# A change to a kernel

A Trainium2 kernel in raw Bass. Each change is traced through the code before it is run; then its result is given, and at the end why.

## The inputs

From the reference program:

~~~python
D_MODEL = 1024
BATCH = 1
SEQ = 256
DEPTH = 2
SC_GROUPS = 8
SC_WIDTH = 512
SC_WIDTH_CONV = 3
CF_GROUPS = 8
CF_WIDTH = 512
CF_WIDTH_CONV = 31
EV_IN = 3 * SC_WIDTH + 2 * CF_WIDTH
EV_OUT_IN = SC_WIDTH + CF_WIDTH
LRU_HEADS = 8
LRU_WIDTH = 512
LRU_BLOCK = LRU_WIDTH // LRU_HEADS
LRU_CONV = 4
LRU_C = 8.0
DIL_PATTERNS = ((128, 1), (512, 4), (2048, 16))
N_DIL_GROUPS = len(DIL_PATTERNS)
DIL_HEADS = 4
DIL_HEAD_DIM = 64
DIL_OUT = DIL_HEADS * DIL_HEAD_DIM
DIL_QKV = N_DIL_GROUPS * DIL_OUT
ATTN_BLOCK = 128
OD_IN = 2 * LRU_WIDTH + 3 * DIL_QKV
OD_OUT_IN = LRU_WIDTH + DIL_OUT
D_FF = 2816
FFN_CONV = 3
N_EVEN = (DEPTH + 1) // 2
N_ODD = DEPTH // 2
EPS = 1e-6
MIX_WIDTH = D_MODEL
POOL_WIDTH = MIX_WIDTH // 2
POOL_WINDOWS = (2, 4, 8, 16)
POOL_GROUPS = len(POOL_WINDOWS)
POOL_GC = POOL_WIDTH // POOL_GROUPS
N_HEADS = 4
QK_NOPE = 128
QK_ROPE = 64
V_HEAD = 128
QK_HEAD = QK_NOPE + QK_ROPE
MLA_WIDTH = N_HEADS * V_HEAD
Q_LORA = 384
KV_LORA = 256
Q_BLOCK = 128
def setup_inputs(seed=0):
    out = dict(first_inputs(seed))
    for name, value in second_inputs(seed + 1).items():
        if name != "x":
            out[name + "_2"] = value
    return out
def setup_inputs(seed=0):
    import zlib
    import numpy as np
    out = dict(_drawn_inputs(seed))
    spreads = {}
    factors = {'ev_cf_conv_b': 4.728,
     'ev_cf_ln_b': 8.0,
     'od_lru_conv_b': 3.863,
     'od_lru_ba': 32.679,
     'od_lru_bx': 8.0,
     'od_q_norm_g': 8.0,
     'od_k_norm_g': 8.0,
     'ffn_conv_b': 8.0,
     'ada_b_2': 6.86,
     'ffn1_norm_2': 8.0,
     'mix_norm_2': 6.043,
     'pool_scale_2': 6.293,
     'q_a_norm_2': 8.0,
     'kv_a_norm_2': 8.0,
     'ffn2_norm_2': 8.0}
    for name, (base, spread) in spreads.items():
        noise = np.random.default_rng([zlib.crc32(name.encode()), seed]).standard_normal(out[name].shape)
        drawn = base * np.exp(spread * noise) if base else spread * noise
        out[name] = __import__('jax').numpy.asarray(drawn.astype(out[name].dtype))
    for name, factor in factors.items():
        out[name] = (out[name] * factor).astype(out[name].dtype)
    return out
~~~

## The kernel

This version passes the check below. Parts that the changes do not touch are left out, as marked.

~~~python
from contextlib import ExitStack
import concourse.bass as bass
from concourse import mybir
F32 = mybir.dt.float32
F32R = mybir.dt.float32r
BF16 = mybir.dt.bfloat16
I32 = mybir.dt.int32
ALU = mybir.AluOpType
ACT = mybir.ActivationFunctionType
AX = mybir.AxisListType
P = 128
D = 1024
S = 256
KD = D // P
# ... lines 15 to 19 left out
NB = S // P
RAW = 3
SPL = 3
UNIT = 2048
ADA_RING = 4
N_ADA = 18
# ... lines 26 to 30 left out
def param_rows():
    r = []
    for l in range(2):
        r.append((f"mixn{l}", "mix_norm_g", (l,), 8))
        r.append((f"ffnn{l}", "ffn_norm_g", (l,), 8))
    r.append(("scw", "ev_sc_conv_w", (0,), 12))
    r.append(("cfb", "ev_cf_conv_b", (0,), 4))
    r.append(("lng", "ev_cf_ln_g", (0,), 4))
    r.append(("lnb", "ev_cf_ln_b", (0,), 4))
    r.append(("lcw", "od_lru_conv_w", (0,), 16))
    r.append(("lcb", "od_lru_conv_b", (0,), 4))
    r.append(("lba", "od_lru_ba", (0,), 4))
    r.append(("lbx", "od_lru_bx", (0,), 4))
    r.append(("lam", "od_lru_lam", (0,), 4))
    r.append(("c", "c_2", (), 8))
    r.append(("qng", "od_q_norm_g", (0,), 1))
    r.append(("kng", "od_k_norm_g", (0,), 1))
    r.append(("cfw", "ev_cf_conv_w", (0,), 124))
    for l in range(2):
        r.append((f"fcw{l}", "ffn_conv_w", (l,), 66))
        r.append((f"fcb{l}", "ffn_conv_b", (l,), 22))
    for l in range(2):
        r.append((f"adab{l}", "ada_b_2", (l,), 72))
    for l in range(2):
        r.append((f"n1{l}", "ffn1_norm_2", (l,), 8))
        r.append((f"n2{l}", "mix_norm_2", (l,), 8))
        r.append((f"n3{l}", "ffn2_norm_2", (l,), 8))
        r.append((f"ps{l}", "pool_scale_2", (l,), 4))
        r.append((f"qa{l}", "q_a_norm_2", (l,), 3))
        r.append((f"kva{l}", "kv_a_norm_2", (l,), 2))
    r.append(("fin", "final_norm_2", (), 8))
    return r
# ... lines 63 to 74 left out
        free[g] -= e[3]
    return cols, len(free), [P - f for f in free]
PCOL, NPG, PG_ROWS = place_params()
# ... lines 78 to 89 stand in the diff
    def put(name, v):
        a, n = CONST[name]
        c[:v.shape[0], a:a + n] = v.reshape(v.shape[0], n)
    put("ident", np.eye(P, dtype=np.float32))
    q = np.arange(P)[:, None]
    k = np.arange(2 * P)[None, :]
# ... lines 96 to 116 left out
    for g in range(4):
        w = 2 ** (g + 1)
        e[:, g] = (w / np.minimum(np.arange(16) + 1, w)).astype(np.float32)
    put("edge", e)
    inv = (np.float32(1.0) / np.power(np.float32(10000.0), np.arange(0, 64, 2, dtype=np.float32) / np.float32(64))).astype(np.float32)
    put("freq", np.tile(inv, 4)[:, None])
    pk = np.zeros((P, 7), np.float32)
# ... lines 124 to 130 stand in the diff
        self.eng, self.sem, self.n = eng, sem, 0
    def mark(self, ins):
        ins.then_inc(self.sem, 1)
        self.n += 1
        return self.n
    def wait(self, n):
        self.eng.wait_ge(self.sem, n)
    def link(self, ins):
        self.wait(self.mark(ins))
# ... lines 140 to 147 left out
U0, NUNITS = stream()
FFNS = ["ffn0", "ffn1", "fa0", "fb0", "fa1", "fb1"]
UNIT_SIZE = {}
for _l in range(2):
    UNIT_SIZE[U0[f"w_in{_l}"] + 2] = KD * 192
    UNIT_SIZE[U0[f"q_b{_l}"]] = UNIT_SIZE[U0[f"q_b{_l}"] + 1] = 3 * 384
# ... lines 154 to 160 stand in the diff
for _name, _k in ([("mix0", 4), ("y_ev", 4), ("ffn0", 4), ("mix1", 4), ("y_od", 3), ("ffn1", 4)]
                  + [(f"{_s}{_l}", _k) for _l in range(2) for _s, _k in
                     (("fa", 4), ("w", 4), ("cqn", 1), ("yw", 4), ("fb", 4))]):
    FILL[_name] = _n
    _n += _k
NORMS = ["mix0", "ffn0", "mix1", "ffn1", "fa0", "w0", "fb0", "fa1", "w1", "fb1", "final"]
# ... lines 167 to 176 left out
N_PAR = len(param_rows()) + 2
# ... lines 178 to 187 left out
def build(nc, A, const, out):
    ctx = ExitStack()
    with ctx:
        def sb(name, shape, dt=F32):
            return ctx.enter_context(nc.sbuf_tensor(name, shape, dt))
        def sem(name):
            return ctx.enter_context(nc.semaphore(name))
        raw = sb("raw", [P, RAW, UNIT])
# ... lines 196 to 198 left out
        X = sb("X", [P, KD, S])
        HP = sb("HP", [P, KD, 2, S], F32R)
        HH, HL = HP[:, :, 0, :], HP[:, :, 1, :]
        T = sb("T", [P, KD, S])
        Z = sb("Z", [P, 6720])
        WK = sb("WK", [P, 4608])
        FX = sb("FX", [P, KD * RW], F32R)
        XH = FX[:].rearrange("p (k s) -> p k s", s=RW)
        XL = sb("XL", [P, KD, S], F32R)
        FP = [FX[:, KD * RW - 1024:], FX[:, 0:1024]]
# ... lines 209 to 214 stand in the diff
        PR = sb("PR", [P, (NPG - 1) * P + PG_ROWS[-1]])
        MOD = sb("MOD", [P, N_ADA * KD])
        CN = sb("CN", [P, NCONST])
        GM = sb("GM", [P, 6, KD])
        HG = sb("HG", [P, 4, KD])
        CA = sb("CA", [P, KD])
        SM = sb("SM", [P, 48])
        COS = sb("COS", [P, S])
        SIN = sb("SIN", [P, S])
        RT = sb("RT", [P, 512])
# ... lines 225 to 229 left out
        def bank(i, a=0, n=512, rows=slice(0, P)):
            return PS[rows, i, a:a + n]
        def banks(i, n):
            return PS[:, i:i + n, :].rearrange("p b c -> p (b c)")
        def cn(name, rows=P):
            a, n = CONST[name]
            return CN[0:rows, a:a + n]
        def pc(name, i=0, n=1):
            return PR[:, PCOL[name] + i:PCOL[name] + i + n]
        def cols(t, a, n, w=S):
            return t[:, a:a + n * w].rearrange("p (t s) -> p t s", s=w)
        def pairs(ap, w=S):
            return ap.rearrange("p (t s) -> p t s", s=w)
# ... lines 243 to 249 stand in the diff
        w_used = sem("w_used")
        ada_in = [sem(f"ada_in{i}") for i in range(ADA_RING)]
        ada_sum = sem("ada_sum")
        ada_used = sem("ada_used")
        ada_out = sem("ada_out")
        ada_rows, ada_taken = sem("ada_rows"), sem("ada_taken")
        aux_in = [sem(f"aux_in{i}") for i in range(3)]
        dv, av = sem("dv"), sem("av")
        x_ready = sem("x_ready")
        sq_ready = sem("sq_ready")
        stat, root = sem("stat"), sem("root")
        t_ready = sem("t_ready")
        hh_ready, h_ready = sem("hh_ready"), sem("h_ready")
        hr_ready, lr_ready = sem("hr_ready"), sem("lr_ready")
        acc = sem("acc")
        g_copy, g_sum = sem("g_copy"), sem("g_sum")
        u_copy, u_sum = sem("u_copy"), sem("u_sum")
        g_first = sem("g_first")
        g_tap = sem("g_tap")
        g_act = sem("g_act")
        f_ready = sem("f_ready")
        fh_ready, fl_ready = sem("fh_ready"), sem("fl_ready")
        z_out = sem("z_out")
        o_done = sem("o_done")
        events = {}
        def ev(name):
            if name not in events:
                events[name] = sem("ev_" + name)
            return events[name]
# ... lines 279 to 324 left out
        def parts_of(n):
            c = UNIT_SIZE.get(n, UNIT)
            src = raw[:, n % RAW, 0:c]
            if n - U0["q_b0"] not in (0, 1) and n - U0["q_b1"] not in (0, 1):
                return [(lambda w: w[:, n % SPL, 0:c], src)]
            src = src.rearrange("p (k h c) -> p k h c", k=3, h=2)
            def place(a, m):
                return lambda w: w[:, n % SPL, 0:c].rearrange("p (k n) -> p k n", k=3)[:, :, a:a + 2 * m].rearrange(
                    "p k (h c) -> p k h c", h=2)
            return [(place(0, HN), src[:, :, :, 0:HN]), (place(2 * HN, HR), src[:, :, :, HN:HN + HR])]
# ... lines 335 to 342 stand in the diff
                slot = raw[:, n % RAW, 0:UNIT_SIZE.get(n, UNIT)]
                sp.dma_start(view(slot), src).then_inc(raw_in[n % RAW], 16)
            def load_in(n0, w, order, width):
                w = w.rearrange("(k p) n -> p k n", p=P)
                k = w.shape[1]
                for i, pair in enumerate(order):
                    c = min(256, width - 256 * pair)
                    load(n0 + i, w[:, :, 256 * pair:256 * pair + c], lambda s: s.rearrange("p (k n) -> p k n", k=k))
            aw = A["ada_w_2"].rearrange("l (k p) n -> p l k n", p=P)
            def load_ada(step):
                g, k = divmod(step, KD)
                if step >= ADA_RING:
                    sp.wait_ge(ada_sum, step - ADA_RING + 1)
                l, v = divmod(g, N_ADA // 2)
                sp.dma_start(ada[:, step % ADA_RING], aw[:, l, k, v * D:(v + 1) * D]).then_inc(ada_in[step % ADA_RING], 16)
            def load_ffn(name, gate, up, down):
# ... lines 359 to 371 left out
                for j in range(NFB):
# ... lines 373 to 377 left out
                        tall(n0 + 4 + 3 * j, j)
                        ada_part(j, 2, 3)
# ... lines 380 to 386 stand in the diff
            load_in(U0["od_out"], A["od_w_out"][0], range(4), D)
            load_ffn("ffn1", A["ffn_w_gate"][1], A["ffn_w_up"][1], A["ffn_w_down"][1])
            for l in range(2):
                load_ffn(f"fa{l}", A["ffn1_w_gate_2"][l], A["ffn1_w_up_2"][l], A["ffn1_w_down_2"][l])
                load_in(U0[f"w_in{l}"], A["w_in_2"][l], W_ORDER, 1216)
                wq = A["w_q_b_2"][l].rearrange("(k p) n -> p k n", p=P)
# ... lines 393 to 399 left out
            for b in range(NB):
                sp.wait_ge(ev("o_sb"), 2 * (b + 1))
                sp.dma_start(out[0].rearrange("(b p) d -> b p d", p=P)[b],
                             Z[:, b * D:(b + 1) * D]).then_inc(o_done, 16)
            sp.wait_ge(o_done, 16 * NB)
        @block.gpsimd
        def _(pool):
# ... lines 407 to 410 left out
            for h in range(8):
                for W, src in ((PW, A["od_lru_wa"]), (PX, A["od_lru_wx"])):
                    s = 64 * (h % 2)
                    pool.dma_start(W[s:s + 64, h // 2, s:s + 64], src[0, h]).then_inc(aux_in[0], 16)
            pool.wait_ge(ev("lru_gates"), 4)
            pool.dma_start(PW[:], A["pool_w_2"][0].rearrange("g c d -> c g d")).then_inc(aux_in[1], 16)
            pool.wait_ge(ev("pool_full"), 1)
            pool.dma_start(PW[:], A["pool_w_2"][1].rearrange("g c d -> c g d")).then_inc(aux_in[2], 16)
        @block.tensor
        def _(pe):
            mm = pe.matmul
            H, F = (HH, HL), (FH, FL)
            def raw_unit(n, dst, shift, first=None, between=None, narrow=P):
                w = weights(n, KD)
                rows = (P, narrow)
                width = RW if shift else S
                v = 4 * NORMS.index(first) if first else 0
                for m in range(2):
                    if m and first in ADA_GAP and first[0] == "f":
                        pe.wait_ge(ada_taken, list(ADA_GAP).index(first) + 1)
# ... lines 431 to 474 left out
            def spin(n, bk=5):
                for _ in range(n):
                    mm(pairs(bank(bk), P), lhsT=ZB[:], rhs=over(ZB[:], 4), start=True, stop=True)
# ... lines 478 to 497 left out
            def norm(name):
                v = NORMS.index(name)
                for t in range(KD):
                    if t % 2 == 0:
                        pe.wait_ge(sq_ready, 4 * v + t // 2 + 1)
                    last = mm(bank(7, 0, S), lhsT=cn("ones"), rhs=cols(WK, 0, KD)[:, t, :],
                              start=t == 0, stop=t == KD - 1)
                last.then_inc(stat, 1)
# ... lines 506 to 563 left out
            def attend(st, l, rounds):
# ... lines 565 to 588 left out
                def values(r):
# ... lines 590 to 593 left out
                    for dst, chain in rd["values"]:
                        for i, (v, c) in enumerate(chain):
                            last = mm(dst, lhsT=v, rhs=WK[:, rd["PT"] + c * P:rd["PT"] + (c + 1) * P],
                                      start=i == 0, stop=i == len(chain) - 1)
# ... lines 598 to 636 stand in the diff
            def qk_stat(i):
                pe.wait_ge(z_out, 9 + 4 + i + 1)
                if i:
                    pe.wait_ge(ev("qk_root"), i)
                mm(bank(7), lhsT=cn("headones"), rhs=WK[:, (i % 2) * 512:(i % 2 + 1) * 512],
                   start=True, stop=True).then_inc(ev("qk_stat"), 1)
            first_units(U0["od_in"], "mix1")
            for u in range(3, 13):
                pe.wait_ge(z_out, 9 + {3: 1, 4: 1, 5: 3, 6: 3}.get(u, u - 3))
# ... lines 646 to 648 left out
                if u in (3, 4):
                    pe.wait_ge(aux_in[0], 16 * 16)
                    for t in (2 * u - 6, 2 * u - 5):
                        pe.wait_ge(ev("lru_xc"), t + 1)
                        if t >= 2:
                            pe.wait_ge(ev("lru_tanh"), t - 1)
# ... lines 655 to 659 left out
                if 5 <= u <= 10:
                    if u in (6, 10):
                        pe.wait_ge(ev("lru_tanh"), 4)
# ... lines 663 to 668 left out
            pe.wait_ge(z_out, 22)
# ... lines 670 to 686 left out
            for l in range(2):
# ... lines 688 to 692 left out
                for u in range(3, 5):
# ... lines 694 to 696 left out
                    if u == 3:
                        pe.wait_ge(ev("mq_sq"), 3 * l + 3)
                        for a, c, k in ((0, 0, 3), (3, S, 2)):
                            for t in range(k):
                                last = mm(bank(7, c, S), lhsT=cn("ones"), rhs=cols(WK, 0, 5)[:, a + t, :],
# ... lines 702 to 708 stand in the diff
                        pe.wait_ge(h_ready, FILL[f"cqn{l}"] + 1)
                    hq = lambda p, k: H[p][:, k, :]
                    if i == 1:
                        pe.wait_ge(ada_taken, list(ADA_GAP).index(f"w{l}") + 1)
# ... lines 713 to 761 left out
            for b in range(NB):
                for h in range(2):
                    for t in range(4):
                        if b == 0:
                            pe.wait_ge(t_ready, 4 * NORMS.index("final") + (4 * h + t) // 2 + 1)
                        last = pe.transpose(bank(2 * b + h, t * P, P), T[:, 4 * h + t, b * P:(b + 1) * P], cn("ident"))
                    last.then_inc(ev("out_turned"), 1)
# ... lines 769 to 789 stand in the diff
                act.wait_ge(raw_in[n % RAW], 16 * (n // RAW + 1) + 16 * (6 // RAW) * off)
                if n >= SPL:
                    act.wait_ge(w_used, n - SPL + 1 + 6 * off)
                for dst, src in parts_of(n):
                    last = A_(dst(wh), src, ACT.Copy)
                last.then_inc(hi_done, 1)
            def raw(name, c, gain, shift=None, after=None):
                act.wait_ge(x_ready, 4 * NORMS.index(name) + c + 1)
                if after is not None and c == 2:
                    act.wait_ge(w_used, after)
                if gain is not None:
                    if shift is not None and c in (0, 2):
                        A_(XH[:, 2 * c:2 * c + 4, S:RW], SH[:, shift, 2 * c:2 * c + 4, :], ACT.Copy)
                    for t in (2 * c, 2 * c + 1):
                        last = A_(XH[:, t, 0:S], X[:, t, :], ACT.Copy, scale=gain(t))
                    last.then_inc(hr_ready, 1)
                for i in {0: (0,), 1: (1,), 2: (), 3: (2, 3)}[c]:
                    A_(cols(WK, 0, KD)[:, 2 * i:2 * i + 2, :], X[:, 2 * i:2 * i + 2, :], ACT.Square).then_inc(sq_ready, 1)
            def ada_take(name, bk):
                act.wait_ge(ada_rows, list(ADA_GAP).index(name) + 1)
                A_(AR[0:4, :].rearrange("p (h c) -> p h c", h=2), PS[0:4, bk:bk + 2, :], ACT.Copy).then_inc(ada_taken, 1)
            def norm(name, shift=None, deferred=None):
                v = NORMS.index(name)
                if deferred is not None:
                    hi(deferred)
                act.wait_ge(stat, v + 1)
                A_(RT[:, 0:S], bank(7, 0, S), ACT.Sqrt, scale=1.0 / D, bias=cn("eps")).then_inc(root, 1)
                def half(i):
                    for c in (i, i + 1):
                        act.wait_ge(t_ready, 4 * v + c + 1)
                        if shift is None:
                            A_(HH[:, 2 * c:2 * c + 2, :], T[:, 2 * c:2 * c + 2, :], ACT.Copy).then_inc(hh_ready, 1)
                        else:
                            for t in (2 * c, 2 * c + 1):
                                last = A_(HH[:, t, :], T[:, t, :], ACT.Identity, bias=MOD[:, shift + t:shift + t + 1])
                            last.then_inc(hh_ready, 1)
                return lambda: half(0), lambda: half(2)
            def fill(chunks, ready):
                for c in range(chunks):
                    ready(c)
                    A_(HH[:, 2 * c:2 * c + 2, :], T[:, 2 * c:2 * c + 2, :], ACT.Copy).then_inc(hh_ready, 1)
# ... lines 831 to 837 left out
            def ffn(f, chain):
                n0, fb, conv = U0[FFNS[f]], f * NFB, f < 2
                def part(j, par, ng, nu, nd, off=0, mid=None):
# ... lines 841 to 849 left out
                    if conv:
                        act.wait_ge(g_sum, j + (fb + 1))
                        for m in range(2):
                            c = PCOL[f"fcw{f}"] + 2 * 22 + m
                            b = PCOL[f"fcb{f}"] + m
                            last = A_(C[:, m * S:(m + 1) * S], E[:, m * S:(m + 1) * S], ACT.Identity,
                                      scale=PR[:, bass.ds(2 * j + c, 1)], bias=PR[:, bass.ds(2 * j + b, 1)])
# ... lines 857 to 862 left out
                    if start and not conv:
                        for m in range(2):
                            last = A_(C[:, m * S:(m + 1) * S], C[:, m * S:(m + 1) * S], ACT.Silu,
                                      bias=BI[:, 4 * j + m:4 * j + m + 1])
                        last.then_inc(g_act, 1)
                    else:
                        A_(C, C, ACT.Silu).then_inc(g_act, 1)
# ... lines 870 to 872 left out
                    if not start:
                        A_(pairs(G), PS[:, 6:8, S:], ACT.Copy).then_inc(u_copy, 1)
# ... lines 875 to 878 left out
                    if isinstance(j, int) and j == 0:
                        A_(TF[0], pairs(G), ACT.Copy).then_inc(fh_ready, 1)
                    else:
                        A_(FP[par][:, 0:512], G, ACT.Copy).then_inc(fh_ready, 1)
# ... lines 883 to 893 left out
            def softmax(st, l, rounds):
# ... lines 895 to 904 left out
                def turned(r):
# ... lines 906 to 908 left out
                        act.wait_ge(ev(st + "_o"), l * R + r)
                    n = rd["w"] * len(rd["heads"])
# ... lines 911 to 926 stand in the diff
            for u in range(8):
                act.wait_ge(w_used, n0 + u + 1)
                if u == 1:
                    second()
                if u < 3:
                    hi(n0 + u + 3)
                if u == 1:
                    act.wait_ge(z_out, 2)
                    A_(WK[:, 0:512], WK[:, 0:512], ACT.Tanh, scale=0.5).then_inc(ev("g_tanh"), 1)
# ... lines 936 to 938 left out
                elif u == 3:
                    act.wait_ge(z_out, 3)
                    A_(WK[:, 512:1024], b, ACT.Tanh, scale=0.5).then_inc(ev("g_tanh"), 1)
                elif u < 6:
                    A_(Z[:, EV["B"] + 512 * (u - 4):][:, 0:512], b, ACT.Copy).then_inc(z_out, 1)
                else:
                    A_(Z[:, EV["C"] + 512 * (u - 6):][:, 0:512], b, ACT.Copy).then_inc(z_out, 1)
                if u >= 3:
# ... lines 947 to 956 stand in the diff
                   bias=pc("lnb", t)).then_inc(ev("y_cf"), 1)
            def ready(c):
# ... lines 959 to 963 left out
            def lam_exp():
                act.wait_ge(ev("lam_abs"), 1)
                A_(SM[:, 32:36], SM[:, 32:36], ACT.Exp, scale=-1.0).then_inc(ev("lam_exp"), 1)
# ... lines 967 to 970 left out
            first, second = norm("mix1", deferred=U0["od_in"] + 2)
            n0 = U0["od_in"]
            def lru_tanh(t):
                act.wait_ge(ev("lru_gates"), t + 1)
                b = 4 + t % 2
                A_(T[:, 4 + t, :], bank(b, 0, S), ACT.Tanh, scale=0.5, bias=SM[:, t:t + 1])
                A_(WK[:, 1024 + t * S:1024 + (t + 1) * S], bank(b, S, S), ACT.Tanh, scale=0.5,
                   bias=SM[:, 4 + t:5 + t]).then_inc(ev("lru_tanh"), 1)
            def lru_decay(t):
                act.wait_ge(ev("lru_tanh"), t + 1)
                A_(T[:, 4 + t, :], T[:, 4 + t, :], ACT.Tanh, scale=SM[:, 8 + t:9 + t],
                   bias=SM[:, 8 + t:9 + t]).then_inc(ev("lru_decay"), 1)
            for u in range(13):
# ... lines 984 to 989 left out
                elif u == 2:
                    act.wait_ge(z_out, 12)
                    A_(Z[:, OD["G"]:OD["G"] + 512], Z[:, OD["G"]:OD["G"] + 512], ACT.Gelu_apprx_tanh)
                elif u < 4:
                    A_(Z[:, OD["G"] + 512 * (u - 2):][:, 0:512], b, ACT.Gelu_apprx_tanh).then_inc(z_out, 1)
                elif u < 10:
# ... lines 996 to 998 left out
                    A_(Z[:, OD["Q"] + 512 * i:][:, 0:512], b, ACT.Copy).then_inc(ev("qk_out"), 1)
                    if i >= 2:
                        act.wait_ge(ev("qk_stat"), i - 1)
                    A_(WK[:, (i % 2) * 512:(i % 2 + 1) * 512], b, ACT.Square).then_inc(z_out, 1)
                else:
# ... lines 1004 to 1013 stand in the diff
                    act.wait_ge(ev("lru_decay"), 4)
                    A_(WK[:, 2048:3072], T[:, 4:8, :].rearrange("p t s -> p (t s)"), ACT.Sqrt).then_inc(ev("lru_sqrt"), 1)
                if 5 <= u <= 10:
# ... lines 1017 to 1020 left out
                    A_(RT[:], bank(7), ACT.Sqrt, bias=cn("eps")).then_inc(ev("qk_root"), 1)
            rounds = dilated_rounds()
            exps, turned = softmax("dil", 0, rounds)
            def taken(r):
# ... lines 1025 to 1028 left out
                A_(T[:, 4 + t:4 + t + n, rd["b"] * P:(rd["b"] + 1) * P],
                   PS[:, 7, t * P:(t + n) * P].rearrange("p (t s) -> p t s", s=P), ACT.Copy).then_inc(ev("dil_taken"), 1)
# ... lines 1031 to 1047 left out
            for l in range(2):
# ... lines 1049 to 1057 left out
                first, second = norm(f"w{l}", shift=m0 + 24, deferred=U0[f"w_in{l}"] + 2)
                n0 = U0[f"w_in{l}"]
                for u in range(5):
# ... lines 1061 to 1071 left out
                    elif u == 2:
                        act.wait_ge(ev("mq_raw"), 3 * l + 3)
                        z = Z[:, ML["C"] + 1024:][:, 0:S]
                        A_(z, z, ACT.Identity, bias=BI[:, 4:5]).then_inc(ev("mq_out"), 1)
                        act.wait_ge(ev("mq_out"), 3 * l + 3)
                        A_(WK[:, 1024:1280], z, ACT.Square).then_inc(ev("mq_sq"), 1)
                        z = Z[0:64, ML["KX"]:ML["KX"] + S]
                        A_(z, z, ACT.Identity, bias=BI[0:64, 5:6])
# ... lines 1080 to 1091 stand in the diff
                A_(Z[:, ML["QN"]:ML["QN"] + 512], bank(0), ACT.Copy).then_inc(ev("q_out"), 1)
                hi(nq + 3)
                act.wait_ge(w_used, nq + 2)
                A_(Z[:, ML["QN"] + 512:ML["QN"] + 1024], bank(2), ACT.Copy).then_inc(ev("q_out"), 1)
                A_(Z[:, ML["QR"]:ML["QR"] + 512], bank(1), ACT.Copy).then_inc(ev("q_out"), 1)
                hi(nq + 4)
                act.wait_ge(w_used, nq + 3)
                for b in range(NB):
                    A_(Z[:, ML["V"] + 512 * b:][:, 0:512], bank(5 + 2 * b), ACT.Copy).then_inc(ev("v_out"), 1)
# ... lines 1101 to 1103 left out
                def taken(r):
                    rd = rounds[r]
                    act.wait_ge(ev("mla_o"), 2 * l + r + 1)
                    A_(T[:, 4:8, r * P:(r + 1) * P], pairs(bank(rd["o"]), P), ACT.Copy).then_inc(ev("mla_taken"), 1)
# ... lines 1108 to 1124 left out
            for b in range(NB):
                act.wait_ge(ev("out_turned"), 2 * b + 1)
                A_(Z[:, b * D:b * D + 512], bank(2 * b), ACT.Copy).then_inc(ev("o_sb"), 1)
                act.wait_ge(ev("out_turned"), 2 * b + 2)
                A_(Z[:, b * D + 512:(b + 1) * D], bank(2 * b + 1), ACT.Copy).then_inc(ev("o_sb"), 1)
        @block.vector
        def _(dve):
            own = Steps(dve, dv)
            tt, ts, stt = dve.tensor_tensor, dve.tensor_scalar, dve.scalar_tensor_tensor
            def lo(n, off=0):
                if n >= NUNITS:
                    return
                dve.wait_ge(hi_done, n + 1 + 6 * off)
                for dst, src in parts_of(n):
                    last = tt(dst(wl), src, dst(wh).bitcast(F32), ALU.subtract)
                last.then_inc(split_done, 1)
            def ada_read(name, bk=6):
                at, n = ADA[name], ADA_GAP[name]
                dve.wait_ge(ada_used, list(ADA_GAP).index(name) + 1)
                m = MOD[:, KD * at:KD * (at + n)].rearrange("p (v t) -> p v t", t=KD)
                tt(m, bank(bk, 0, 4 * KD).rearrange("p (t v) -> p v t", v=4)[:, 0:n, :], m, ALU.add).then_inc(ada_out, n)
# ... lines 1146 to 1152 left out
            def norm(name, gain, shift=None, deferred=None, before=None):
                v = NORMS.index(name)
                if name != "final":
                    raw_lo(name, 3, gain)
                if before is not None:
                    lo(before)
                if deferred is not None:
                    lo(deferred)
                dve.wait_ge(root, v + 1)
                own.link(dve.reciprocal(RS[:, 0:S], RT[:, 0:S]))
                def chunk(c):
                    dve.wait_ge(x_ready, 4 * v + c + 1)
                    for t in (2 * c, 2 * c + 1):
                        last = stt(T[:, t, :], X[:, t, :], gain(t), RS[:, 0:S], ALU.mult, ALU.mult)
                    last.then_inc(t_ready, 1)
                def rest(c):
                    dve.wait_ge(hh_ready, FILL[name] + c + 1)
                    dve.wait_ge(t_ready, 4 * v + c + 1)
                    if shift is None:
                        tt(HL[:, 2 * c:2 * c + 2, :], T[:, 2 * c:2 * c + 2, :], HH[:, 2 * c:2 * c + 2, :].bitcast(F32),
                           ALU.subtract).then_inc(h_ready, 1)
                    else:
                        for t in (2 * c, 2 * c + 1):
                            last = stt(HL[:, t, :], T[:, t, :], MOD[:, shift + t:shift + t + 1],
                                       HH[:, t, :].bitcast(F32), ALU.add, ALU.subtract)
                        last.then_inc(h_ready, 1)
                if name == "final":
                    for c in range(4):
                        chunk(c)
                    return
                def half(c):
                    chunk(c)
                    chunk(c + 1)
                    rest(c)
                    rest(c + 1)
                return lambda: half(0), lambda: half(2)
# ... lines 1189 to 1310 left out
            def attention(st, l, rounds):
                R = len(rounds)
                def masked(r):
# ... lines 1314 to 1321 left out
                    if st == "dil":
                        m = mask[:, :, P:2 * P] if rd["b"] == 0 else mask
                        kk = m.shape[2]
                        if rd["b"] == 0:
                            shape = lambda a: a.rearrange("p (h g k) -> p h g k", h=n, k=kk)
                            m = m.unsqueeze(1).to_broadcast([P, n, 3, kk])
                        else:
                            shape = lambda a: a.rearrange("p (h k) -> p h k", h=n)
# ... lines 1330 to 1338 left out
                    ts(SM[:, c + 4:c + 4 + n], SM[:, c:c + n], -rd["scale"], None, ALU.mult).then_inc(ev(st + "_max"), 1)
# ... lines 1340 to 1348 left out
                        s = WK[:, rd["S"] + i * w:rd["S"] + (i + 1) * w]
                        last = ts(s, s, SM[:, c + 12 + i:c + 13 + i], None, ALU.mult)
                    last.then_inc(ev(st + "_probs"), 1)
# ... lines 1352 to 1360 stand in the diff
            own.link(dve.tensor_copy(ang, RS[:, S:2 * S].bitcast(I32)))
            own.link(ts(ang, ang, cn("freq"), None, ALU.mult))
# ... lines 1363 to 1365 left out
            src = ang
            for part in two_pi_parts():
                own.link(stt(r, k, -part, src, ALU.mult, ALU.add))
                src = r
            r2 = WK[:, 3840:4096]
            own.link(ts(r2, r, TWO_PI / 4, None, ALU.add))
            own.link(ts(k, r2, TWO_PI / 2, -TWO_PI, ALU.is_gt, ALU.mult))
            own.link(tt(r2, r2, k, ALU.add))
# ... lines 1374 to 1392 stand in the diff
            def half_cols(l, i):
                m = 72 * l + 48 * i
                own.link(ts(HG[:, 2 * l + i, :], MOD[:, m + 16:m + 24], 0.5, None, ALU.mult))
            def shift_cols(l, i):
                m = MOD[:, 72 * l + 24 * i:72 * l + 24 * i + 8]
# ... lines 1398 to 1404 left out
            for u, dst in enumerate((Z[:, EV["A"]:EV["A"] + 512], WK[:, 0:512], Z[:, EV["A"] + 512:EV["A"] + 1024])):
                dve.wait_ge(w_used, n0 + u + 1)
                b = (0, 4, 2)[u]
                tt(pairs(dst), PS[:, b:b + 2, 0:S], over(RS[:, 0:S], 2), ALU.mult).then_inc(z_out, 1)
                if u == 0:
                    first()
                    lo(n0 + 3)
# ... lines 1412 to 1417 stand in the diff
                dve.wait_ge(z_out, 1 + 2 * i)
                g = WK[:, 512 * i:512 * (i + 1)]
                own.link(ts(g, g, 0.5, 0.5, ALU.mult, ALU.add))
                own.mark(tt(U[:, 2 * i:2 * i + 2, 30:], pairs(g), pairs(Z[:, EV["A"] + 512 * i:][:, 0:512]), ALU.mult))
# ... lines 1422 to 1440 left out
            for i in range(2):
                tt(SP_[:, 2 * i:2 * i + 2, 2:], pairs(bank(2 + i)), pairs(Z[:, EV["C"] + 512 * i:][:, 0:512]),
                   ALU.mult).then_inc(z_out, 1)
            dve.wait_ge(z_out, 9)
# ... lines 1445 to 1471 left out
            def lru_cols():
# ... lines 1473 to 1495 left out
            first, second = norm("mix1", mixn1, deferred=U0["od_in"] + 2, before=U0["od_in"] + 1)
# ... lines 1497 to 1589 left out
            for l in range(2):
# ... lines 1591 to 1602 left out
                first, second = norm(f"w{l}", gain(1), shift=m0 + 24, deferred=U0[f"w_in{l}"] + 2, before=U0[f"w_in{l}"] + 1)
                n0 = U0[f"w_in{l}"]
                for u in range(3):
                    dve.wait_ge(w_used, n0 + u + 1)
                    b = (5, 0, 2)[u]
                    if u < 2:
                        tt(pairs(Z[:, ML["C"] + 512 * u:][:, 0:512]), PS[:, b:b + 2, 0:S], over(RS[:, 0:S], 2), ALU.mult)
                        dve.tensor_reduce(BI[:, 2 * u:2 * u + 2], PS[:, b:b + 2, S:RW], AX.X, ALU.add).then_inc(ev("mq_raw"), 1)
                    else:
# ... lines 1612 to 1614 left out
                        dve.tensor_reduce(BI[0:64, 5:6], PS[0:64, 3, S:RW], AX.X, ALU.add).then_inc(ev("mq_raw"), 1)
# ... lines 1616 to 1622 left out
                for u in range(1, 4):
                    lo(n0 + u + 3)
                dve.wait_ge(ev("mq_root"), l + 1)
                own.link(dve.reciprocal(RS[:], RT[:]))
                ZC = cols(Z, ML["C"], 5)
# ... lines 1628 to 1637 stand in the diff
                for g in range(4):
                    d = 2 ** g
                    a = 2 ** (g + 1) - 1
                    own.link(tt(dst[:, g:, a:], src[:, g:, a:], src[:, g:, a - d:16 + S - d], ALU.add))
                    src, dst, other = dst, other, dst
# ... lines 1643 to 1663 left out
                dve.wait_ge(ev("tables"), 2)
# ... lines 1665 to 1717 left out
~~~

## The check

Each version is built for the chip and then run in the instruction-level simulator with its race detector on. The run must end, and the outputs must be finite and agree with the reference within bounds. A version can fail by a data race, a semaphore race, a deadlock, NaN or inf, wrong values, a read of memory that it has not written, or a refusal by the build. The simulator fills memory that was never written with NaN and refuses most reads of bytes that still belong to an earlier tile.

## Change 1, to the kernel above

~~~diff
--- before.py
+++ after.py
@@ -78,12 +78,13 @@
 CONST = {}
 def const_layout():
     at = 0
-    for name, n in (("ident", P), ("mask", 3 * 2 * P), ("ones", P), ("headones", P), ("rot", P), ("cmask", 2 * P),
-                    ("krdup", P), ("krrot", P), ("pick", 7), ("edge", 4 * 16), ("freq", 1), ("eps", 1), ("one", 1)):
+    for name, n in (("ident", P), ("ones", P), ("freq", 1), ("eps", 1), ("mask", 3 * 2 * P), ("headones", P), ("rot", P),
+                    ("cmask", 2 * P), ("krdup", P), ("krrot", P), ("pick", 7), ("edge", 4 * 16)):
         CONST[name] = (at, n)
         at += n
     return at
 NCONST = const_layout()
+NFIRST = 2 * P + 2
 def constants():
     import numpy as np
     c = np.zeros((P, NCONST), np.float32)
@@ -124,7 +125,6 @@
     pk[:, 3] = 1.0
     put("pick", pk)
     put("eps", np.full((P, 1), EPS, np.float32))
-    put("one", np.ones((P, 1), np.float32))
     return c
 class Steps:
     def __init__(self, eng, sem):
@@ -154,7 +154,7 @@
 for _i in range(4):
     UNIT_SIZE[U0["od_out"] + _i] = 6 * 256
 EV_ORDER = [6, 8, 7, 9, 0, 1, 2, 3, 4, 5]
-EV_BANK = {3: 6, 4: 0, 5: 1, 6: 4, 7: 5, 8: 2, 9: 3}
+EV_BANK = {3: 0, 4: 1, 5: 6, 6: 4, 7: 5, 8: 2, 9: 3}
 OD_ORDER = list(range(13))
 W_ORDER = [2, 3, 4, 0, 1]
 FILL, _n = {}, 0
@@ -209,6 +209,7 @@
         FH = [f[:, 0:512].rearrange("p (k s) -> p k s", s=S) for f in FP]
         FL = [f[:, 512:1024].rearrange("p (k s) -> p k s", s=S) for f in FP]
         TF = sb("FH0", [P, 2, S], F32R)[:], sb("FL0", [P, 2, S], F32R)[:]
+        G0 = sb("G0", [P, KD])
         SH = sb("SH", [P, 6, KD, 2], F32R)
         BI = sb("BI", [P, 8])
         AR = sb("AR", [P, D])
@@ -243,7 +244,9 @@
         def over(ap, n):
             return ap.unsqueeze(1).to_broadcast([ap.shape[0], n, ap.shape[1]])
         mask = cn("mask").rearrange("p (g k) -> p g k", g=3)
-        x_in, const_in, par_in, pos_in = sem("x_in"), sem("const_in"), sem("par_in"), sem("pos_in")
+        mixn_in, const2_in = sem("mixn_in"), sem("const2_in")
+        x_half = [sem("x_half0"), sem("x_half1")]
+        const_in, par_in, pos_in = sem("const_in"), sem("par_in"), sem("pos_in")
         raw_in = [sem(f"raw_in{i}") for i in range(RAW)]
         hi_done = sem("hi_done")
         split_done = sem("split_done")
@@ -335,8 +338,9 @@
         block = ctx.enter_context(nc.Block())
         @block.sync
         def _(sp):
-            sp.dma_start(Z[:, 0:2048].rearrange("p (b d) -> p b d", b=NB),
-                         A["x"][0].rearrange("(b p) d -> p b d", p=P)).then_inc(x_in, 16)
+            for h in range(2):
+                sp.dma_start(Z[:, 0:2048].rearrange("p (b d) -> p b d", b=NB)[:, :, 512 * h:512 * h + 512],
+                             A["x"][0].rearrange("(b p) d -> p b d", p=P)[:, :, 512 * h:512 * h + 512]).then_inc(x_half[h], 16)
             def load(n, src, view, off=0):
                 if n >= RAW:
                     sp.wait_ge(split_done, n - RAW + 1 + 6 * off)
@@ -380,7 +384,23 @@
                     else:
                         ada_part(j, 0, 1, 2, 3)
                         tall(n0 + 32, j)
-            load_in(U0["ev_in"], A["ev_w_in"][0], EV_ORDER, 2560)
+            w = A["ev_w_in"][0]
+            load_in(U0["ev_in"], w, EV_ORDER[:3], 2560)
+            sp.dma_start(CN[:, NFIRST:], const[:, NFIRST:]).then_inc(const2_in, 16)
+            for name, src, index, rows in param_rows():
+                g, r = divmod(PCOL[name], P)
+                v = A[src]
+                for i in index:
+                    v = v[i]
+                dst = AR[r:r + rows, g * P:(g + 1) * P]
+                if name in ("qng", "kng"):
+                    for h in range(2):
+                        sp.dma_start(dst[:, 64 * h:64 * h + 64], v.unsqueeze(0)).then_inc(par_in, 16)
+                    continue
+                if len(v.shape) == 2:
+                    v = v.rearrange("k c -> (k c)")
+                sp.dma_start(dst, v.rearrange("(t p) -> t p", p=P)).then_inc(par_in, 16)
+            load_in(U0["ev_in"] + 3, w, EV_ORDER[3:], 2560)
             load_in(U0["ev_out"], A["ev_w_out"][0], range(4), D)
             load_ffn("ffn0", A["ffn_w_gate"][0], A["ffn_w_up"][0], A["ffn_w_down"][0])
             load_in(U0["od_in"], A["od_w_in"][0], OD_ORDER, 3328)
@@ -598,39 +618,47 @@
                     last.then_inc(ev(st + "_o"), 1)
                 return scores, turn, values
             pe.wait_ge(const_in, 16)
-            pe.wait_ge(x_in, 16)
+            pe.wait_ge(mixn_in, 16)
+            pe.transpose(bank(4, 0, KD), AR[0:KD, 640:768], cn("ident")[0:KD, 0:KD]).then_inc(ev("mixn_turned"), 1)
             for i in range(4):
+                pe.wait_ge(x_half[i // 2], 16)
                 for m in range(2):
                     for b in range(NB):
                         last = pe.transpose(bank(i, m * S + b * P, P), Z[:, b * D + (2 * i + m) * P:][:, 0:P], cn("ident"))
                 last.then_inc(ev("x_turned"), 1)
-            pe.wait_ge(par_in, 16 * N_PAR)
-            for g in range(NPG):
-                r = PG_ROWS[g]
-                last = pe.transpose(bank(4 + g // 4, (g % 4) * P, r), WK[0:r, g * P:(g + 1) * P], cn("ident")[0:r, 0:r])
-            last.then_inc(ev("par_turned"), 1)
             pe.wait_ge(ev("zeros"), 1)
+            def turn_params():
+                pe.wait_ge(const2_in, 16)
+                pe.wait_ge(par_in, 16 * N_PAR)
+                pe.wait_ge(root, 1)
+                for g in range(NPG):
+                    r = PG_ROWS[g]
+                    last = pe.transpose(bank(6 + g // 4, (g % 4) * P, r), AR[0:r, g * P:(g + 1) * P], cn("ident")[0:r, 0:r])
+                last.then_inc(ev("par_turned"), 1)
             def first_units(n0, name):
                 raw_unit(n0, 0, False, first=name, between=lambda: norm(name))
                 raw_unit(n0 + 1, 4, False)
                 raw_unit(n0 + 2, 2, False)
+                if name == "mix0":
+                    turn_params()
             first_units(U0["ev_in"], "mix0")
             for u in range(3, 10):
-                if u >= 4:
-                    pe.wait_ge(z_out, (u - 2) // 2)
+                pe.wait_ge(z_out, {3: 1, 4: 1, 5: 1, 6: 2, 7: 2, 8: 3, 9: 3}[u])
+                if u == 5:
+                    pe.wait_ge(ev("par_out"), NPG)
                 project(U0["ev_in"] + u, EV_BANK[u], fill="mix0" if u == 3 else None)
             pe.wait_ge(ev("g_tanh"), 2)
-            spin(112, 6)
+            spin(112, 0)
             pe.wait_ge(ev("cf_conv"), 4)
             for t in range(4):
                 last = mm(bank(7, 0, S), lhsT=cn("ones"), rhs=cols(Z, 1144, 4)[:, t, :], start=t == 0, stop=t == 3)
             last.then_inc(ev("ln_sum"), 1)
-            spin(12, 6)
+            spin(12, 0)
             pe.wait_ge(ev("ln_sq"), 1)
             for t in range(4):
                 last = mm(bank(7, 0, S), lhsT=cn("ones"), rhs=cols(WK, 0, 4)[:, t, :], start=t == 0, stop=t == 3)
             last.then_inc(ev("ln_var"), 1)
-            spin(20, 6)
+            spin(20, 0)
             for u in range(4):
                 project(U0["ev_out"] + u, u, fill="y_ev" if u == 0 else None)
             ffn(0, "ffn0")
@@ -702,7 +730,6 @@
                                           start=t == 0, stop=t == k - 1)
                         last.then_inc(ev("mq_stat"), 1)
                 ada_sum_rows(f"w{l}", 2)
-                spin(26, 1)
                 for i in range(2):
                     w = weights(U0[f"q_b{l}"] + i, 3)
                     if i == 0:
@@ -769,21 +796,9 @@
         @block.scalar
         def _(act):
             A_ = act.activation
-            act.dma_start(CN[:], const).then_inc(const_in, 16)
+            act.dma_start(CN[:, 0:NFIRST], const[:, 0:NFIRST]).then_inc(const_in, 16)
+            act.dma_start(AR[0:KD, 640:768], A["mix_norm_g"][0].rearrange("(t p) -> t p", p=P)).then_inc(mixn_in, 16)
             act.dma_start(RS[:, S:2 * S].bitcast(I32), A["positions_2"].to_broadcast([P, S])).then_inc(pos_in, 16)
-            for name, src, index, rows in param_rows():
-                g, r = divmod(PCOL[name], P)
-                v = A[src]
-                for i in index:
-                    v = v[i]
-                dst = WK[r:r + rows, g * P:(g + 1) * P]
-                if name in ("qng", "kng"):
-                    for h in range(2):
-                        act.dma_start(dst[:, 64 * h:64 * h + 64], v.unsqueeze(0)).then_inc(par_in, 16)
-                    continue
-                if len(v.shape) == 2:
-                    v = v.rearrange("k c -> (k c)")
-                act.dma_start(dst, v.rearrange("(t p) -> t p", p=P)).then_inc(par_in, 16)
             def hi(n, off=0):
                 if n >= NUNITS:
                     return
@@ -911,16 +926,13 @@
                     A_(WK[:, rd["PT"]:rd["PT"] + n], banks(rd["pt"], rd["ns"])[:, 0:n],
                        ACT.Copy).then_inc(ev(st + "_turned"), 1)
                 return exps, turned
-            for n in range(3):
-                hi(n)
-            act.wait_ge(ev("angles"), 2)
-            A_(SIN[:], WK[:, 3584:3840], ACT.Sin).then_inc(ev("tables"), 1)
-            A_(COS[:], WK[:, 3840:4096], ACT.Sin).then_inc(ev("tables"), 1)
-            act.wait_ge(ev("par_out"), NPG)
-            A_(CA[:], pc("c", 0, 8), ACT.Silu).then_inc(ev("silu_c"), 1)
+            act.wait_ge(ev("mixn_out"), 1)
             act.wait_ge(const_in, 16)
+            hi(0)
             for c in range(4):
-                raw("mix0", c, lambda t: pc("mixn0", t))
+                raw("mix0", c, lambda t: G0[:, t:t + 1])
+            hi(1)
+            hi(2)
             first, second = norm("mix0")
             first()
             n0 = U0["ev_in"]
@@ -947,10 +959,15 @@
                     hi(n0 + u + 3)
             hi(n0 + 11)
             hi(n0 + 12)
+            act.wait_ge(ev("angles"), 2)
+            A_(SIN[:], WK[:, 3584:3840], ACT.Sin).then_inc(ev("tables"), 1)
+            A_(COS[:], WK[:, 3840:4096], ACT.Sin).then_inc(ev("tables"), 1)
             act.wait_ge(ev("ln_diff"), 1)
             A_(WK[:, 0:1024], Z[:, EV["A"]:EV["A"] + 1024], ACT.Square).then_inc(ev("ln_sq"), 1)
             act.wait_ge(ev("ln_var"), 1)
             A_(RT[:, 0:S], bank(7, 0, S), ACT.Sqrt, scale=1.0 / CF, bias=cn("eps")).then_inc(ev("ln_root"), 1)
+            act.wait_ge(ev("par_out"), NPG)
+            A_(CA[:], pc("c", 0, 8), ACT.Silu).then_inc(ev("silu_c"), 1)
             act.wait_ge(ev("ln_normed"), 1)
             for t in range(4):
                 A_(T[:, 4 + t, :], cols(Z, EV["A"], 4)[:, t, :], ACT.Silu, scale=pc("lng", t),
@@ -1004,10 +1021,11 @@
                     A_(cols(Z, OD["V"], 2, QKV)[:, :, 256 * (u - 10):256 * (u - 9)], pairs(b),
                        ACT.Copy).then_inc(z_out, 1)
                 hi(n0 + u + 3)
+                if u in (3, 4):
+                    act.wait_ge(ev("lru_cols"), 1)
+                    for t in (2 * u - 6, 2 * u - 5):
+                        lru_tanh(t)
                 if u == 4:
-                    act.wait_ge(ev("lru_cols"), 1)
-                    for t in range(4):
-                        lru_tanh(t)
                     for t in range(4):
                         lru_decay(t)
                 if u == 5:
@@ -1080,12 +1098,15 @@
                     else:
                         A_(cols(Z, ML["U"], 4, 16 + S)[:, 2 * (u - 3):2 * (u - 2), 16:], pairs(b),
                            ACT.Copy).then_inc(ev("pool_in"), 1)
+                    if u == 4:
+                        act.wait_ge(ev("mq_normed"), 5 * l + 5)
+                        A_(HH[:, 0:5, :], pairs(Z[:, 0:1280]), ACT.Copy).then_inc(hh_ready, 1)
                     hi(n0 + u + 3)
-                act.wait_ge(ev("mq_stat"), l + 1)
-                A_(RT[:, 0:S], bank(7, 0, S), ACT.Sqrt, scale=1.0 / 384, bias=cn("eps"))
-                A_(RT[:, S:2 * S], bank(7, S, S), ACT.Sqrt, scale=1.0 / 256, bias=cn("eps")).then_inc(ev("mq_root"), 1)
-                act.wait_ge(ev("mq_normed"), 5 * l + 5)
-                A_(HH[:, 0:5, :], pairs(Z[:, 0:1280]), ACT.Copy).then_inc(hh_ready, 1)
+                    if u == 3:
+                        act.wait_ge(ev("mq_stat"), l + 1)
+                        A_(RT[:, 0:S], bank(7, 0, S), ACT.Sqrt, scale=1.0 / 384, bias=cn("eps"))
+                        A_(RT[:, S:2 * S], bank(7, S, S), ACT.Sqrt, scale=1.0 / 256,
+                           bias=cn("eps")).then_inc(ev("mq_root"), 1)
                 nq = U0[f"q_b{l}"]
                 ada_take(f"w{l}", 2)
                 act.wait_ge(w_used, nq + 1)
@@ -1352,9 +1373,6 @@
                 return masked, probs
             dve.memset(SM[:, 15:16], 0.0).then_inc(f_ready, 1)
             dve.memset(SM[:, 14:15], 0.0).then_inc(fl_ready, 1)
-            for i in range(4):
-                dve.wait_ge(ev("x_turned"), i + 1)
-                dve.tensor_copy(X[:, 2 * i:2 * i + 2, :], pairs(bank(i))).then_inc(x_ready, 1)
             dve.wait_ge(pos_in, 16)
             dve.wait_ge(const_in, 16)
             ang, k, r = WK[:, 3072:3328], WK[:, 3328:3584], WK[:, 3584:3840]
@@ -1374,19 +1392,17 @@
             top = 3.1415925
             ts(r, r, top, -top, ALU.min, ALU.max).then_inc(ev("angles"), 1)
             ts(r2, r2, top, -top, ALU.min, ALU.max).then_inc(ev("angles"), 1)
-            dve.wait_ge(ev("par_turned"), 1)
-            for g in range(NPG):
-                dve.tensor_copy(PR[:, g * P:g * P + PG_ROWS[g]],
-                                bank(4 + g // 4, (g % 4) * P, PG_ROWS[g])).then_inc(ev("par_out"), 1)
-            dve.wait_ge(ev("par_out"), NPG)
-            for l in range(2):
-                own.mark(dve.tensor_copy(MOD[:, 72 * l:72 * l + 72], pc(f"adab{l}", 0, 72)))
-            for n in range(3):
-                lo(n)
-            mixn0 = lambda t: pc("mixn0", t)
+            dve.wait_ge(ev("mixn_turned"), 1)
+            dve.tensor_copy(G0[:], bank(4, 0, KD)).then_inc(ev("mixn_out"), 1)
+            for i in range(4):
+                dve.wait_ge(ev("x_turned"), i + 1)
+                dve.tensor_copy(X[:, 2 * i:2 * i + 2, :], pairs(bank(i))).then_inc(x_ready, 1)
+            dve.wait_ge(ev("mixn_out"), 1)
+            lo(0)
+            mixn0 = lambda t: G0[:, t:t + 1]
             for c in range(3):
                 raw_lo("mix0", c, mixn0)
-            first, second = norm("mix0", mixn0)
+            first, second = norm("mix0", mixn0, before=1, deferred=2)
             def gain_cols(l, i):
                 m = 72 * l + 24 * i
                 own.link(stt(GM[:, 3 * l + i, :], MOD[:, m + 8:m + 16], 1.0, pc(f"n{i + 1}{l}", 0, KD), ALU.add, ALU.mult))
@@ -1412,6 +1428,13 @@
                 if u == 1:
                     second()
                     lo(n0 + 4)
+            dve.wait_ge(ev("par_turned"), 1)
+            for g in range(NPG):
+                dve.tensor_copy(PR[:, g * P:g * P + PG_ROWS[g]],
+                                bank(6 + g // 4, (g % 4) * P, PG_ROWS[g])).then_inc(ev("par_out"), 1)
+            dve.wait_ge(ev("par_out"), NPG)
+            for l in range(2):
+                own.mark(dve.tensor_copy(MOD[:, 72 * l:72 * l + 72], pc(f"adab{l}", 0, 72)))
             for i in range(2):
                 lo(n0 + 5 + i)
                 dve.wait_ge(ev("g_tanh"), 1 + i)
@@ -1628,10 +1651,10 @@
                 for t in range(5):
                     c, g = (0, pc(f"qa{l}", t)) if t < 3 else (S, pc(f"kva{l}", t - 3))
                     stt(ZC[:, t, :], ZC[:, t, :], g, RS[:, c:c + S], ALU.mult, ALU.mult).then_inc(ev("mq_normed"), 1)
-                lo(n0 + 7)
                 dve.wait_ge(hh_ready, FILL[f"cqn{l}"] + 1)
                 dve.wait_ge(ev("mq_normed"), 5 * l + 5)
                 tt(HL[:, 0:5, :], pairs(Z[:, 0:1280]), HH[:, 0:5, :].bitcast(F32), ALU.subtract).then_inc(h_ready, 1)
+                lo(n0 + 7)
                 dve.wait_ge(ev("pool_in"), 2 * l + 2)
                 WA, WB = cols(WK, 0, 4, 16 + S), cols(WK, 1088, 4, 16 + S)
                 src, dst, other = UP, WA, WB
~~~

### Trace

1. The hunks, in order.
 - CONST reordered: ident, ones, freq, eps come first; "one" is dropped; NFIRST = 258.
 - EV_BANK: u=3 to bank 0, 4 to 1, 5 to 6.
 - New G0 [P, 8]; x_in is split into x_half[0..1]; mixn_in and const2_in are new.
 - sync: x arrives in two column halves; CN[:, 258:] and the parameter rows are issued after the third ev_in unit, into AR instead of WK.
 - PE: transposes mix_norm_g from AR into bank 4; parameters are turned after the first units into banks 6 and 7; waits and spin banks change; spin(26, 1) goes.
 - ACT: CN[:, 0:258] and AR[0:8, 640:768] are loaded; the parameter loads go; hi(1) and hi(2) move after raw; Sin and silu_c move later; lru_tanh and the MLA stat/normed steps move earlier.
 - DVE: x copies after angles, G0 copy, parameter copies after the loop of three units, lo(n0 + 7) after the HL write.

2. Constants. ident is 0..127, ones 128..255, freq 256, eps 257, so NFIRST = 2·128 + 2 = 258 covers exactly these four. The early readers use ident (transposes), ones (norm), freq (angles) and eps (Sqrt). Later names come through const2_in, which only PE waits on, in `turn_params`. DVE reads of mask, edge and the like follow `par_turned`, incremented by PE after that wait, so the order reaches DVE; ACT reaches it through `par_out`. "one" has no printed reader; its absence in the omitted lines cannot be seen.

3. AR and the two loads. Is AR [P, 1024] wide enough? Row counts: 32+12+4·3+16+16+8+2+124 = 222; ffn 2·88 = 176; ada 144; the per-layer rows 2·33 = 66; final 8. The total is 616, which needs at least five groups of 128, so columns 0..639 if NPG is 5. The mix rows sit at AR[0:8, 640:768], the sixth group, which the choice of 640 matches. The parameters therefore miss it. With NPG = 5, group 4 lands in bank 6 + 1 = 7 at column 0, and groups 0..3 fill bank 6.

4. par_in counts. N_PAR = len(param_rows()) + 2: one DMA per row and one extra for each of qng and kng. The total 16·N_PAR matches, with all increments on one queue and one full-total wait. Partial transfers cannot satisfy a full total.
 AR is later written by `ada_take` on ACT. Its first use follows ada_rows, which PE increments long after the parameter transposes in PE order; for ACT the earlier wait on `par_out` covers those reads too.

5. Was AR fully written for the rows read? Each transpose reads AR[0:r, g·128:(g+1)·128] with r = PG_ROWS[g], all covered by placement. The mixn transpose reads [8, 128] and writes bank 4 columns 0..7 with ident[0:8, 0:8]. It waits for const_in and mixn_in. G0 is wholly written, [128, 8].

6. Bank 4 reuse. G0's copy on DVE reads bank 4. `raw_unit(n0 + 1, 4, False)` later writes bank 4. PE needs weights(n0 + 1), hence split_done by lo(1), issued by DVE after the copy and after the wait on `mixn_out` 1. That closes it.
 Bank 0 holds turned x; raw_unit n0 writes banks 0 and 1. Its operands need XL from raw_lo and lo(0), which DVE does after the four X copies. XH comes from ACT after x_ready. Bank 2 is likewise covered for unit n0 + 2.

7. x halves. Half h brings columns 512h..512h+511; i = 0, 1 need columns 0..511, and i = 2, 3 need 512..1023. `x_half[i // 2]` fits. Each semaphore has one DMA, so 16 means all landed.

8. DVE and ACT start order: is there a cycle? ACT waits mixn_out; DVE first waits pos_in and const_in, does angles, then G0. PE transposes need DMAs only. ACT issues its three DMAs before waiting. DVE then copies X, and lo(0) needs hi(0), which ACT runs after mixn_out and which needs raw_in of unit 0. ACT raw c waits x_ready. DVE raw_lo needs hr_ready; chunk 3 is inside norm. Then lo(1), lo(2) need hi(1), hi(2), which follow raw on ACT. `norm` on DVE then waits root, which ACT gives after stat, which PE gives between the halves of unit 0. Unit 0 needs hr/lr and split_done 1, and the norm between its halves needs sq_ready. No cycle.
 SP: unit 3 waits split_done ≥ 1, after the parameter loads are issued; parameter loads wait for nothing. Fine.

9. WK and the angles. Angles occupy WK[3072:4096]; the parameters formerly sat in WK[0:NPG·128]. ACT's Square writes cols(WK, 0, 8), columns 0..2047, disjoint. With Sin moved to after the ev loop, does anything overwrite WK[3072:4096] before Sin? Printed writers in between use WK[0:2048] and Z. The cf convolution lines are left out, and hold DVE's possible use. The position source is RS[:, S:2S], read at the angles' start; the reciprocal in `norm` writes only RS[:, 0:S]. The `tables` reader waits for 2 at the MLA rope. Two Sin increments only.

10. turn_params writes banks 6 and 7. Bank 7 was the norm's statistic, read by ACT Sqrt, which increments root; `pe.wait_ge(root, 1)` closes it. Bank 6 has no earlier printed writer. DVE reads banks 6 and 7 after par_turned. Next PE writers: project u=5 to bank 6, u=7 to bank 5, and bank 7 for ln_sum. `u == 5` waits par_out ≥ NPG, covering both banks.
 u=3 and u=4 write banks 0 and 1, whose reader is DVE's u=0 product, z_out 1. Both wait z_out 1.

11. z_out as a shared count. Increments: DVE for u=0,1,2, ACT for u=3..7. Old waits: u=4..5 need 1, u=6..7 need 2, u=8..9 need 3. ACT's u=3 waits z_out 3, so the first three increments are all DVE's, ordered. Bank 4 (u=6) needs DVE's second: 2. Banks 2, 3 (u=8, 9) need the third: 3. u=5's wait of 1 holds. ACT's u=1 tanh waits z_out 2, unchanged. DVE waits `z_out, 1 + 2i`: 1, 3.
 Does DVE's parameter section stall PE? DVE waits par_turned, issued after unit 2 and root; PE u=3 needs lo(n0+3) and the fill h_ready from first()/second(), both issued before it. u=5 weights need lo(n0+5), after the par copies, which need only PE earlier. ACT in u<8 does hi(n0+u+3), no par_out. No cycle.

12. Spin moved to bank 0, writing 512 columns. Bank 0 now holds u=3's gate projection, read by ACT at Tanh (u=3) and incremented into g_tanh 2. PE waits g_tanh ≥ 2 first. Does anything else read bank 0 then? The gate's second half in bank 0, `b`, only. SP_ reads banks 2, 3, and u=4,5 (banks 1, 6) are copied by ACT; spin formerly used bank 6, which now holds u=5's projection, and bank 0 is covered by the g_tanh wait. After spin, ev_out u=0 writes bank 0, PE only.

13. silu_c moved after ln_root. CA's readers are ada sums, whose wait is in left-out lines; SP's ada loads and the ADA consumers begin in load_ffn("ffn0"), later than ev_out. PE's ev_out needs y_cf and hi's, none of which waits on CA. ACT `par_out` has long arrived. pc("lng") on ACT follows that wait. MOD copies via own.mark come before later readers' own waits.

14. lru_tanh split. ACT at u=3 does t=0,1 and at u=4 t=2,3. It needs lru_cols and lru_gates. PE gates at u=3 for t=0,1, waiting lru_xc; PE for t=2,3 waits lru_tanh 1, 2. So ACT at u=3 waits PE gates issued at PE u=3, after project u=3 or before; ACT does hi(n0+6) first. DVE must supply lru_xc 1, 2 and lru_cols without needing ACT beyond u=3, for example z_out or lo of u=4+. Those lines are left out (1473 to 1495 and 1497 to 1589). lru_xc for t=0,1 comes from u=0,1 style projections on DVE, while z_out waits at PE for u=3 and 4 are 9 + 1. DVE's lo(n0+7) follows hi(n0+7), after ACT u=4. Should DVE do that before lru_xc 2, it would block; nothing printed shows it. Does PE project u=4 need ACT past u=3's tanh? Its weights come from hi(n0+4), done at u=1.

15. MLA. ACT at u=3 waits mq_stat, which PE issues at u=3 after mq_sq 3. ACT did mq_sq by u=2. hi(n0+6) precedes that wait. Then RT, mq_root, DVE normalises: before it DVE ran lo(n0+4..6), and hi(n0+6) is issued at u=3 before mq_stat. At u=4 ACT waits mq_normed before hi(n0+7); DVE's lo(n0+7) used to come before the hh_ready wait, and would deadlock, but it has been moved after the HL write. HH's fill happens before hi(n0+7). Is HH free of PE reads? PE u=4 projects from H, and ACT's u=4 step waited w_used n0+5, so all such reads ended; DVE's HL write waits hh_ready, following it. The Z[0:1280] source is unaffected.
 Does PE u=4 need anything later? Weights n0+4 were split earlier. Bank 7 statistic is read before any later writer through `mq_root`-driven hh_ready.
 Dropping spin(26, 1) removes writes only; bank 1's readers are untouched.

16. HL ordering against `lo(n0 + 7)`: PE q_b unit 0 is n0+5 and unit 1 n0+6, split already; kv at n0+7 comes later. No cycle.

17. Weighing. All printed chains close. The riskiest new access is ACT's wait on mq_normed before hi(n0+7), closed by DVE's moved `lo(n0 + 7)`; next is the parameter turn into banks 6 and 7, closed by `root` 1 and `par_out` NPG. Residual doubt lies in left-out DVE lines around lru_xc and WK[3072:4096]. The forecast is that the version passes.

Verdict before the run: it passes the check (chance of passing: 77 in 100).

### Result

The version passed the check.

## Why change 1 passed

A near version failed with a semaphore race:

~~~text
SemaphoreRace: PE (I-917) waits for semaphore $102 x_in >= 16, which can be met by SP (I-52) (incremented it to 16) and also by SP (I-53) (incremented it to 32): on hardware the wait may pass after either.
~~~

From that version to this one (the hunks that bear on the fault; 4 others are left out):

~~~diff
--- before.py
+++ after.py
@@ -246,5 +246,6 @@
         mask = cn("mask").rearrange("p (g k) -> p g k", g=3)
         mixn_in, const2_in = sem("mixn_in"), sem("const2_in")
-        x_in, const_in, par_in, pos_in = sem("x_in"), sem("const_in"), sem("par_in"), sem("pos_in")
+        x_half = [sem("x_half0"), sem("x_half1")]
+        const_in, par_in, pos_in = sem("const_in"), sem("par_in"), sem("pos_in")
         raw_in = [sem(f"raw_in{i}") for i in range(RAW)]
         hi_done = sem("hi_done")
@@ -340,5 +341,5 @@
             for h in range(2):
                 sp.dma_start(Z[:, 0:2048].rearrange("p (b d) -> p b d", b=NB)[:, :, 512 * h:512 * h + 512],
-                             A["x"][0].rearrange("(b p) d -> p b d", p=P)[:, :, 512 * h:512 * h + 512]).then_inc(x_in, 16)
+                             A["x"][0].rearrange("(b p) d -> p b d", p=P)[:, :, 512 * h:512 * h + 512]).then_inc(x_half[h], 16)
             def load(n, src, view, off=0):
                 if n >= RAW:
@@ -621,5 +622,5 @@
             pe.transpose(bank(4, 0, KD), AR[0:KD, 640:768], cn("ident")[0:KD, 0:KD]).then_inc(ev("mixn_turned"), 1)
             for i in range(4):
-                pe.wait_ge(x_in, 16 * (i // 2 + 1))
+                pe.wait_ge(x_half[i // 2], 16)
                 for m in range(2):
                     for b in range(NB):
~~~

The easiest place to break was the split load of x. Two `sp.dma_start` calls now bring the column halves, and PE starts transposing after the first. The lines that keep this right are `.then_inc(x_half[h], 16)` and `pe.wait_ge(x_half[i // 2], 16)`: each semaphore has one DMA, so 16 can only mean that this half has landed. The near version sent both halves to `x_in` and waited for `16 * (i // 2 + 1)`. Its message names that wait at 16, which SP (I-52) or SP (I-53) can meet. The rule comes from the message. The Trainium skill's DMA page supports it: a DMA's engines finish independently, so a later DMA's early increments can fill the count of an earlier one. `par_in` still has many DMAs on one semaphore, but its only printed wait is for the whole total, `16 * N_PAR`.

The bank moves hold too. `pe.wait_ge(root, 1)` precedes the writes to bank 7, `par_out` precedes u=5 in bank 6, and z_out 1 precedes u=3 in bank 0. Four hunks between the near version and this one are left out, so whether it differs in those lines cannot be seen here; its message does not speak of them.

On a chip. No chip run of this version is shown, and a pass in the simulator leaves that open.

The trace in hindsight. The forecast was right. Step 7 decided the x load: "Each semaphore has one DMA, so 16 means all landed".

Step 11, "ACT for u=3..7", is false: at u=3 ACT increments `g_tanh`; z_out gets 3 from DVE, 4 from ACT at u=4 to 7, then 2 from DVE, which gives 9.

Step 15, "would deadlock", is false: `hi(n0 + 7)` follows `mq_normed` and the HH copy and needs neither the HL write nor `h_ready`, so the earlier `lo(n0 + 7)` would only wait. Step 17 repeats this by calling the moved line what closes the riskiest access.

Steps 9, 13, 14, 15 and 16 rest partly on left-out lines. The pass settles, for the checker, the doubts about `lru_xc` and WK[3072:4096].

To carry over. When one load is split into several DMAs and the consumer starts after the first, check that each part has its own semaphore, that the only wait is for the full total, or that each later part's increments are ordered after the wait for the earlier parts or after the increments that this wait counts.
